# Transformer trunk: gated recurrence, attention with forget gates, gated feed-forward, norms

A Trainium2 kernel in Tile, and a series of changes to it. Each change is traced through the code, then its result is given.

The kernel normalises eight 128-row tiles of x, forms recurrence, merge-gate, query and key projections, runs causal attention per head, merges, and ends with a gated feed-forward part and a per-layer gate. Most fp32 operands are split into a high and a low part, mostly by `split`, and each contraction step is three matmuls into a PSUM bank; the paired projections go through `winograd`, which needs seven operand blocks. Nearly all SBUF data are views: `fv` into `f_mem`, `sv` and `blk` into `r_mem` slots 0 to 6 or the separate slots 7, 8 and 9, with offsets counted in 256 elements. `Ring` rotates places inside these views, `Feed` and `Weights` load ahead, and DRAM scratch tiles carry intermediates. Tile orders every pair of accesses to the same bytes, at least one of them a write, as the code lists them, so correctness rests on a place being rewritten only after its last reader in code order.

## The inputs

The reference program's inputs, by name, type and shape:

~~~text
x: float32 [1, 1024, 1024]
p: float32 [1, 1, 1024, 256]
ln_in_g: float32 [1024]
ln_in_b: float32 [1024]
w_in: float32 [1, 1024, 7176]
b_forget: float32 [1, 8]
conv_w: float32 [1, 4, 1024]
conv_b: float32 [1, 1024]
rg_w_a: float32 [1, 8, 128, 128]
rg_b_a: float32 [1, 1024]
rg_w_x: float32 [1, 8, 128, 128]
rg_b_x: float32 [1, 1024]
rg_lambda: float32 [1, 1024]
w_branch_att: float32 [1, 1024, 1024]
w_branch_rnn: float32 [1, 1024, 1024]
b_merge: float32 [1, 2, 1024]
w_out: float32 [1, 1024, 1024]
ln_mix_g: float32 [1, 1024]
ln_mix_b: float32 [1, 1024]
w_ffn_in: float32 [1, 1024, 5632]
w_ffn_out: float32 [1, 2816, 1024]
ln_ffn_g: float32 [1, 1024]
ln_ffn_b: float32 [1, 1024]
w_ple: float32 [1, 256, 1024]
w_ple_gate: float32 [1, 1024, 1024]
b_ple_gate: float32 [1, 1024]
ln_ple_g: float32 [1, 1024]
ln_ple_b: float32 [1, 1024]
~~~

## The kernel

This version passes the check below. Parts that the changes do not touch are left out, as marked.

~~~python
import math
from collections import deque
import concourse.bass as bass
import concourse.tile as tile
from concourse import mybir
from concourse.masks import make_identity
from concourse._compat import with_exitstack
F32 = mybir.dt.float32
F32R = mybir.dt.float32r
AF = mybir.ActivationFunctionType
ALU = mybir.AluOpType
P = 128
S = 1024
D = 1024
KC = D // P
NT = S // P
H = 8
DFF = 2816
NF = DFF // P
EPS = 1e-5
ALPHA = float(2 ** 0.25)
VW = 344
GC = math.sqrt(2.0 / math.pi)
GB = 0.044715
MASK = -(2.0 ** 126)
GROUPS = ((0, 8), (8, 8), (16, 6))
def pair_ops(pairs, ahead):
    ops = []
    for a, _ in pairs[:ahead]:
        ops += [(0, a), (1, a)]
    for n, (a, b) in enumerate(pairs):
        nxt = pairs[n + ahead][0] if n + ahead < len(pairs) else None
        ops += [("S1", a, b), ("S2", a, b), ("S4", a, b)]
        ops += [(0, nxt)] if nxt is not None else []
        ops.append(("S3", a, b))
        ops += [(1, nxt)] if nxt is not None else []
        ops.append(("n", b))
    return ops
class Weights:
    def __init__(self, nc, temp):
        self.nc, self.temp = nc, temp
        self.srcs, self.ops, self.last, self.order = [], [], {}, []
        self.entries, self.raw_slots, self.raw, self.ready, self.taken = [], [], {}, [], []
        self.n, self.loaded, self.prepped, self.retired, self.wanted, self.given = 0, 0, -1, set(), 0, []
    def add(self, src):
        self.srcs.append(src)
        return len(self.srcs) - 1
    def extend(self, ops):
        for op in ops:
            for r in op[1:]:
                if r not in self.last:
                    self.order.append(r)
                self.last[r] = len(self.ops)
            self.ops.append(op)
    def plain(self, src):
        r = self.add(src)
        self.extend([(0, r), (1, r)])
# ... lines 58 to 65 left out
    def half(self, r, i):
        t = self.raw[r][0]
        w = t.shape[1] // 2
        return t[:, i * w:(i + 1) * w]
    def src(self, n):
        k, *rs = self.ops[n]
        if k in (0, 1, "n"):
            return self.half(rs[0], 0 if k == 0 else 1)
        return {"S1": self.temp, "S2": self.temp, "S3": self.half(rs[0], 0), "S4": self.half(rs[0], 1)}[k]
# ... lines 75 to 118 left out
    def free(self, n):
        self.entries += [s for s in self.taken[:n] if s[0] not in self.retired]
        self.taken = self.taken[n:]
        self.fill()
    def give(self, n):
        self.wanted = n
    def retire(self, slot):
        self.retired.add(slot)
        self.entries = [e for e in self.entries if e[0] != slot]
class Feed:
    def __init__(self, nc, ring, items, depth):
        self.nc, self.ring, self.items, self.depth, self.raws = nc, ring, deque(items), depth, deque()
# ... lines 131 to 139 left out
    def step(self):
        self.load()
        raw, use = self.raws.popleft()
        use(raw)
        self.load()
class Ring:
    def __init__(self, make, n, first=()):
        self.make, self.n, self.i, self.first = make, n, 0, list(first)
    def __call__(self):
        if self.first:
            return self.first.pop(0)
        self.i += 1
        return self.make((self.i - 1) % self.n)
@with_exitstack
def trunk(ctx, tc, A, out):
    nc = tc.nc
    const = ctx.enter_context(tc.tile_pool(name="const", bufs=1))
    ps = ctx.enter_context(tc.tile_pool(name="ps", bufs=1, space=bass.MemoryType.PSUM))
    dram = ctx.enter_context(tc.tile_pool(name="dram", bufs=1, space=bass.MemoryType.DRAM))
    sm = ctx.enter_context(tc.tile_pool(name="sm", bufs=4))
    mem = ctx.enter_context(tc.tile_pool(name="mem", bufs=1))
    def scratch(name, *shape):
        return dram.tile(list(shape), F32, name=name)
# ... lines 163 to 169 left out
    def psum(i=None):
        if i is None:
            i = banks[0]
            banks.rotate(-1)
        return ps.tile([P, 512], F32, tag=f"b{i}", name="bank")
    def use_banks(ids):
        banks.clear()
        banks.extend(ids)
    r_mem = mem.tile([P, 112 * 256], F32R, name="r_mem")
    g_mem = mem.tile([P, 640], F32R, name="g_mem")
    f_mem = mem.tile([P, 10880], F32, name="f_mem")
    flex = {}
    def retype(i, dt):
        size = 8 if isinstance(i, str) else 16
        flex[i] = mem.tile([P, size * 256], dt, tag=f"s{i}", name=f"s{i}")
# ... lines 185 to 192 left out
    def fv(off, *shape):
        return view(f_mem, off, shape)
    def sv(s, off, *shape):
        if s == 9:
            return view(flex["9a" if off < 8 else "9b"], off % 8, shape)
        return view(flex[s], off, shape) if s in flex else view(r_mem, 16 * s + off, shape)
    def blk(s):
        return sv(s, 0, 4, 512), sv(s, 8, 4, 512)
    def entries(s):
        return [(s, sv(s, 4 * i, D)) for i in range(4)]
    def split(hi, lo, src):
        nc.scalar.copy(hi, src)
        nc.vector.tensor_tensor(lo, src, hi.bitcast(F32), op=ALU.subtract)
    def xs_of(slots):
        def x(k, t):
            hi, lo = blk(slots[2 * t + k // 4])
            return hi[:, k % 4, :], lo[:, k % 4, :]
        return x
    def toks_of(slots, i):
        x, o = xs_of(slots), i % 4 * P
        return [tuple(a[:, o:o + P] for a in x(k, i // 4)) for k in range(KC)]
    def mm3(bank, w, x, first, last):
        nc.tensor.matmul(bank, lhsT=w[0], rhs=x[0], start=first, stop=False)
        nc.tensor.matmul(bank, lhsT=w[0], rhs=x[1], start=False, stop=False)
        nc.tensor.matmul(bank, lhsT=w[1], rhs=x[0], start=False, stop=last)
# ... lines 218 to 228 left out
    def ent(es):
        def w(k):
            e = es[k // 4]
            o = k % 4 * P
            return e[:, o:o + P], e[:, 512 + o:512 + o + P]
        return w
    def w_gemm(x):
        b = gemm_fm(ent(W.take(2)), x, KC)
        W.free(2)
        return b
# ... lines 239 to 259 left out
    def hook():
        if tasks:
            tasks.popleft()()
    def winograd(pairs, blocks, ahead, prologue, new_tile):
        B11, B21, T1, T2, B22, T3, T4 = blocks
        X = {}
        def p1(n):
            X[n] = psum(n % 3)
            product(X[n], B11, True)
        def p2(n):
            y = psum(3)
            product(y, B21, True)
            pairs[n].c11(X[n], y)
        for n in range(ahead):
            p1(n)
            prologue()
            p2(n)
            prologue()
        for n, pr in enumerate(pairs):
            x, z = X.pop(n), psum(4)
            product(z, T1, True)
            pr.p5(z)
            hook()
            product(x, T2, False)
            hook()
            product(z, B22, False)
            pr.c12(x, z)
            hook()
            if n + ahead < len(pairs):
                p1(n + ahead)
                hook()
            if n + 1 == len(pairs):
                w, v, u3 = psum((n + 1) % 3), psum((n + 2) % 3), new_tile()
                product(w, T3, True)
                product(v, T4, True)
                nc.scalar.copy(u3, w)
                nc.vector.tensor_tensor(u3, x, u3, op=ALU.add)
                pr.c22(u3)
                hook()
                nc.vector.tensor_tensor(u3, v, u3, op=ALU.add)
                pr.c21(u3)
                hook()
                break
            product(x, T3, False)
            pr.c22(x)
            hook()
            if n + ahead < len(pairs):
                p2(n + ahead)
                hook()
            product(x, T4, False)
            pr.c21(x)
            hook()
    def norm_stats(st):
        mv = sm.tile([P, 2], F32, tag="mv", name="mv")
        nc.vector.bn_aggr(out=mv, in_=st)
        ve = sm.tile([P, 1], F32, tag="ve", name="ve")
        nc.gpsimd.tensor_scalar(ve, mv[:, 1:2], 1.0, EPS, op0=ALU.mult, op1=ALU.add)
        rs = sm.tile([P, 1], F32, tag="rs", name="rs")
        nc.gpsimd.tensor_tensor(rs, ve, mhalf, op=ALU.pow)
        return rs, mv[:, 0:1]
    def layer_norm(y, g, b, on_act=False):
        st = sm.tile([P, 2, 6], F32, tag="st", name="st")
        for i in range(2):
            nc.vector.bn_stats(out=st[:, i, :], in_=y[:, i * 512:(i + 1) * 512])
        rs, mu = norm_stats(st)
        if on_act:
            nmr = sm.tile([P, 1], F32, tag="nmr", name="nmr")
            nc.gpsimd.tensor_scalar(nmr, mu, rs, -1.0, op0=ALU.mult, op1=ALU.mult)
            nc.scalar.activation(out=y, in_=y, func=AF.Identity, bias=nmr, scale=rs)
        else:
            nc.vector.tensor_scalar(y, y, mu, rs, op0=ALU.subtract, op1=ALU.mult)
        for eng, sl in ((nc.vector, slice(0, 512)), (nc.gpsimd, slice(512, D))):
            eng.tensor_tensor(y[:, sl], y[:, sl], g[:, sl], op=ALU.mult)
            eng.tensor_tensor(y[:, sl], y[:, sl], b[:, sl], op=ALU.add)
    def to_fm(src, s, o):
        pt = psum()
        for j in range(4):
            nc.tensor.transpose(pt[:, j * P:(j + 1) * P], src[:, j * P:(j + 1) * P], ident)
        hi, lo = blk(s)
        split(hi[:, :, o:o + P], lo[:, :, o:o + P], pt.rearrange("p (j t) -> p j t", j=4))
    def halves(y):
        return y[:, :512], y[:, 512:]
    def late_sums(y, j):
        (y1, y2), (y3, y4) = halves(y[j]), halves(y[j + 4])
        nc.vector.tensor_tensor(y3, y4, y3, op=ALU.subtract)
        nc.vector.tensor_tensor(y1, y3, y1, op=ALU.add)
        nc.gpsimd.tensor_tensor(y2, y1, y2, op=ALU.subtract)
    def late_tasks(y, T3, T4):
        def task(j):
            def run():
                to_fm(halves(y[j + 4])[0], T3, j * P)
                to_fm(halves(y[j])[1], T4, j * P)
            return run
        tasks.extend(task(j) for j in range(4))
    def log_sigmoid(t, x, res):
        e, d, z, z2, q = t
        nc.scalar.activation(out=e, in_=x, func=AF.Abs)
        nc.scalar.activation(out=e, in_=e, func=AF.Exp, scale=-1.0)
        nc.vector.tensor_scalar(d, e, 2.0, None, op0=ALU.add)
        nc.vector.reciprocal(d, d)
        nc.vector.tensor_tensor(z, e, d, op=ALU.mult)
        nc.vector.tensor_tensor(z2, z, z, op=ALU.mult)
        nc.vector.tensor_scalar(q, z2, 1.0 / 19.0, None, op0=ALU.mult)
        for c in (17, 15, 13, 11, 9, 7, 5, 3):
            nc.vector.scalar_tensor_tensor(q, q, 1.0 / c, z2, op0=ALU.add, op1=ALU.mult)
        nc.vector.scalar_tensor_tensor(q, q, 1.0, z, op0=ALU.add, op1=ALU.mult)
        nc.vector.tensor_scalar(d, x, 0.0, None, op0=ALU.min)
        nc.vector.scalar_tensor_tensor(res, q, -2.0, d, op0=ALU.mult, op1=ALU.add)
    for i, dt in ((7, F32R), (8, F32R), ("9a", F32), ("9b", F32)):
        retype(i, dt)
    hs = (0, 1, 2, 3)
    rows = [fv(18.75, D), fv(24.5, D)]
    g, b = fv(10.75, D), fv(14.75, D)
    for row, nm in zip(rows, ("ln_in_g", "ln_in_b")):
        nc.scalar.dma_start(row[0:1], A[nm])
    x_tile = Ring(lambda i: sv(9, 4 * i, D), 4)
    xts = []
    def load_x(i):
        xt = x_tile()
        nc.sync.dma_start(xt, A["x"][i * P:(i + 1) * P, :])
        xts.append(xt)
    v_raw = Ring(lambda i: fv(5.375 * i, 4, VW), 2)
    def load_v(c):
        raws = []
        for q in range(2):
            raws.append(v_raw())
            nc.sync.dma_start(raws[q], A["w_v"][c, :, 4 * q:4 * q + 4, :])
        return raws
    def v_view(n):
        o = 64 + 21.5 * n
        return view(r_mem, o, (KC, VW)), view(r_mem, o + 10.75, (KC, VW))
    def split_v_weights(n, raws):
        hi, lo = v_view(n)
        for q, raw in enumerate(raws):
            split(hi[:, 4 * q:4 * q + 4, :], lo[:, 4 * q:4 * q + 4, :], raw)
    ple_raw = Ring(lambda i: fv(30.5 + 4 * i, 2, 512), 3)
    ple_op = {}
    def load_ple(m, t):
        raw = ple_raw()
        nc.sync.dma_start(raw, A[("pT", "w_ple")[m]][:, :, t * 512:(t + 1) * 512])
        return raw
    def split_ple(m, t, raw):
        ple_op[m, t] = hi, lo = sv(8 - m, 8 * t, 2, 512), sv(8 - m, 8 * t + 4, 2, 512)
        split(hi, lo, raw)
    pw_tile = Ring(lambda i: fv(30.5 + 2 * ((i + 2) % 6), 512), 6)
    def ple(t, n):
        (xh, xl), (wh, wl) = ple_op[0, t], ple_op[1, n]
        for i in range(4):
            sl = slice(i * P, (i + 1) * P)
            bk = gemm_tm([(xh[:, k, sl], xl[:, k, sl]) for k in range(2)],
                         [[(wh[:, k, :], wl[:, k, :])] for k in range(2)], (512,))[0]
            pw = pw_tile()
            nc.scalar.mul(pw, bk, 0.5)
            r0 = t * 512 + i * P
            nc.scalar.dma_start(pw_dram[r0:r0 + P, n * 512:(n + 1) * 512], pw)
    warm = const.tile([P, 1], F32, name="warm")
    nc.vector.memset(warm, 0.0)
    nc.scalar.copy(warm, warm)
    p_raws = [load_ple(0, 0), load_ple(1, 0)]
    load_x(0)
    p_raws.append(load_ple(1, 1))
    ident = const.tile([P, P], F32, name="ident")
    make_identity(nc, ident)
    mhalf = const.tile([P, 1], F32, name="mhalf")
    nc.gpsimd.memset(mhalf, -0.5)
    for row, t in zip(rows, (g, b)):
        nc.gpsimd.partition_broadcast(t, row[0:1])
    bm = const.tile([P, 2, KC], F32, name="bm")
    cw = const.tile([P, 4, KC], F32, name="cw")
    cvec = const.tile([P, 4, KC], F32, name="cvec")
    bfg = const.tile([P, H], F32, name="bfg")
    sp4, sp8, ns4, ls8 = (const.tile([P, KC], F32, name=n) for n in ("sp4", "sp8", "ns4", "ls8"))
    hb = const.tile([P, 2, KC], F32, name="hb")
    hm = const.tile([P, 2, KC], F32, name="hm")
    ctok = const.tile([P, NT, H], F32, name="ctok")
    ls_tmp = [fv(22.875 + 0.25 * i, NT * H) for i in range(7)]
    fl, lf = (t.rearrange("p (i h) -> p i h", h=H) for t in ls_tmp[5:])
    W = Weights(nc, fv(28.5, 512))
    W.entries = entries(8)
    W.raw_slots = [fv(30.5 + 4 * i, D) for i in range(3)]
    def flat(w):
        return w.rearrange("p k n -> p (k n)")
    mix_order = [(m, n) for n in range(KC) for m in ("rx", "ga", "q")]
    for i in (0, -4):
        mix_order[i], mix_order[i + 1] = mix_order[i + 1], mix_order[i]
    pair_of = {"rx": "ry", "ga": "gb", "q": "k"}
    W.extend(pair_ops([tuple(W.add(flat(A["w_" + a][n])) for a in (m, pair_of[m])) for m, n in mix_order], 1))
    for nm in ("w_br", "w_ba"):
        for n in range(KC):
            W.plain(flat(A[nm][n]))
    W.extend(pair_ops([tuple(W.add(flat(A[m][n])) for m in ("w_fg", "w_fu")) for n in range(NF)], 2))
    def norm(i):
        layer_norm(xts[i], g, b, on_act=True)
        nc.sync.dma_start(h_dram[i * P:(i + 1) * P, :], xts[i])
        for q in range(2):
            to_fm(xts[i][:, q * 512:(q + 1) * 512], hs[2 * (i // 4) + q], i % 4 * P)
    vt_tile = Ring(lambda i: fv(18.75 + 1.375 * i, VW), 3)
    def v_part(n, c, i):
        hi, lo = v_view(n)
        bank = gemm_tm(toks_of(hs, i), [[(hi[:, k, :], lo[:, k, :])] for k in range(KC)], (VW,))[0]
        vt = vt_tile()
        nc.scalar.copy(vt, bank[:, :VW])
        w = min(VW, D - c * VW)
        nc.scalar.dma_start(v_dram[i * P:(i + 1) * P, c * VW:c * VW + w], vt[:, :w])
        if w < VW:
            nc.vector.tensor_tensor(fl[:, i, :], vt[:, w:], bfg, op=ALU.add)
    split_ple(0, 0, p_raws[0])
    p_raws.append(load_ple(0, 1))
    raws = load_v(2)
    for i in range(1, 4):
        load_x(i)
    for t, src in ((bm, A["b_merge"]), (cw, A["conv_w"]), (cvec, A["rvec"]), (bfg, A["b_forget"].partition_broadcast(P))):
        nc.sync.dma_start(t, src)
    split_ple(1, 0, p_raws[1])
    split_ple(1, 1, p_raws[2])
    norm(0)
    split_ple(0, 1, p_raws[3])
    for t in range(2):
        for n in range(2):
            ple(t, n)
    split_v_weights(0, raws)
    raws = load_v(0)
    norm(1)
    for i in range(NT):
        if i + 4 < NT:
            load_x(i + 4)
        if 1 <= i < NT - 1:
            norm(i + 1)
        v_part(0, 2, i)
        if i == 1:
            split_v_weights(1, raws)
            raws = load_v(1)
        if i >= 2:
            v_part(1, 0, i - 2)
    split_v_weights(0, raws)
# ... lines 495 to 505 left out
    lfT, cT, ones8 = (sv(7, 4 * i, S)[:H] for i in range(3))
    nc.gpsimd.memset(ones8, 1.0)
    v_part(0, 1, 0)
    for q in range(2):
        pt = psum()
        for j in range(4):
            nc.tensor.transpose(pt[:H, j * P:(j + 1) * P], lf[:, q * 4 + j, :], ident)
        nc.vector.tensor_copy(lfT[:, q * 512:(q + 1) * 512], pt[:H, :])
    nc.vector.tensor_tensor_scan(cT, ones8, lfT, 0.0, op0=ALU.mult, op1=ALU.add)
    nc.sync.dma_start(c_dram, cT)
    v_part(0, 1, 1)
    v_part(0, 1, 2)
    pt = psum()
    for i in range(NT):
        nc.tensor.transpose(pt[:, i * H:(i + 1) * H], cT[:, i * P:(i + 1) * P], ident[:H, :H])
    nc.vector.tensor_copy(ctok.rearrange("p i h -> p (i h)"), pt[:, :NT * H])
    hB = (0, 1, 6, 5, 3, 4, 2)
    hh = [fv(4 * i, D) for i in range(4)] + [sv(7, 4 * i, D) for i in range(4)]
    for j in range(4):
        for i in (j, j + 4):
            nc.sync.dma_start(hh[i], h_dram[i * P:(i + 1) * P, :])
    t_tile = Ring(lambda i: fv(24.5 + 2 * i, 512), 2)
    def first_sum(y, j, T1):
        t = t_tile()
        nc.gpsimd.tensor_tensor(t, halves(y[j + 4])[0], halves(y[j])[0], op=ALU.subtract)
        to_fm(t, T1, j * P)
# ... lines 532 to 543 left out
    class Recurrence:
        def __init__(self, n):
            self.n = n
        def c11(self, x, y):
            nc.scalar.copy(rx[:, 3:515], y)
            nc.vector.tensor_tensor(rx[:, 3:515], x, rx[:, 3:515], op=ALU.add)
        def p5(self, z):
            nc.scalar.copy(ur, z)
        def c12(self, x, z):
            nc.scalar.copy(rx[:, 515:], z)
            nc.vector.tensor_tensor(rx[:, 515:], x, rx[:, 515:], op=ALU.add)
            tasks.extend([self.conv1, self.conv2, self.conv3])
        def c22(self, x):
            nc.vector.tensor_tensor(ur, x, ur, op=ALU.add)
        def c21(self, x):
            self.ry = x, ur
            tasks.extend([self.gelu1, self.gate_a, self.gate_x, self.decay, self.root, self.scan, self.put])
# ... lines 561 to 566 left out
        def tap(self, j):
            nc.vector.scalar_tensor_tensor(xc, rx[:, j:j + S], cw[:, j, self.n:self.n + 1], xc, op0=ALU.mult, op1=ALU.add)
        def conv2(self):
            self.tap(1)
            self.tap(0)
        def conv3(self):
            split(*xc_halves, xc)
            split(gh, gl, g_raw)
        def gelu1(self):
            self.sq = [sq_tile(), sq_tile()]
            for sq, ry in zip(self.sq, self.ry):
                nc.scalar.activation(out=sq, in_=ry, func=AF.Square)
                nc.vector.scalar_tensor_tensor(sq, sq, 1.0 / GB, ry, op0=ALU.add, op1=ALU.mult)
# ... lines 580 to 585 left out
        def gate_a(self):
            self.gate(0, ta)
            for sq in self.sq:
                nc.scalar.activation(out=sq, in_=sq, func=AF.Tanh, scale=GC * GB)
        def gate_x(self):
            self.gate(1, ti)
            for sq, ry in zip(self.sq, self.ry):
                nc.vector.scalar_tensor_tensor(sq, sq, 1.0, ry, op0=ALU.add, op1=ALU.mult)
# ... lines 594 to 599 left out
        def root(self):
            nc.vector.scalar_tensor_tensor(a2, a2, 1.0, ta, op0=ALU.add, op1=ALU.mult)
            nc.scalar.activation(out=a2, in_=a2, func=AF.Sqrt, scale=0.25)
        def scan(self):
            nc.vector.tensor_tensor(ti, ti, a2, op=ALU.mult)
            nc.vector.tensor_tensor_scan(a2, xc, ti, 0.0, op0=ALU.mult, op1=ALU.add)
        def put(self):
            n = self.n
            for sq, t in zip(self.sq, range(2)):
                sl = slice(t * 512, (t + 1) * 512)
                nc.vector.scalar_tensor_tensor(sq, sq, 0.5, a2[:, sl], op0=ALU.mult, op1=ALU.mult)
                nc.sync.dma_start(rnn_dram[n * P:(n + 1) * P, sl], sq)
    def dst(t, n, c):
        return t[n * P:(n + 1) * P, c * 512:(c + 1) * 512]
    class MergeGates:
        def __init__(self, n):
            self.n = n
        def put(self, m, t, o, src):
            nc.scalar.activation(out=o, in_=src, func=AF.Tanh, bias=hm[:, m, self.n:self.n + 1], scale=0.5)
            nc.scalar.dma_start(dst((ga_dram, gb_dram)[m], self.n, t), o)
        def first(self, x, y, t):
            o = o_tile()
            nc.scalar.copy(o, y)
            nc.vector.tensor_tensor(o, x, o, op=ALU.add)
            self.put(0, t, o, o)
        def c11(self, x, y):
            self.first(x, y, 0)
        def p5(self, z):
            self.u = o_tile()
            nc.scalar.copy(self.u, z)
        def c12(self, x, z):
            self.first(x, z, 1)
        def c22(self, x):
            nc.vector.tensor_tensor(self.u, x, self.u, op=ALU.add)
            self.put(1, 1, self.u, self.u)
        def c21(self, x):
            self.put(1, 0, o_tile(), x)
            if self.n == KC - 1:
                tasks.extend(attention_start)
    qscale = 1.0 / math.sqrt(P)
    class QueryKey:
        def __init__(self, n):
            self.n = n
        def query(self, x, y, t):
            o = o_tile()
            nc.scalar.mul(o, y, qscale)
            nc.vector.scalar_tensor_tensor(o, x, qscale, o, op0=ALU.mult, op1=ALU.add)
            nc.sync.dma_start(dst(q_dram, self.n, t), o)
        def c11(self, x, y):
            self.query(x, y, 0)
        def p5(self, z):
            self.u = o_tile()
            nc.scalar.copy(self.u, z)
        def c12(self, x, z):
            self.query(x, z, 1)
        def c22(self, x):
            nc.vector.tensor_tensor(self.u, x, self.u, op=ALU.add)
            nc.sync.dma_start(dst(k_dram, self.n, 1), self.u)
# ... lines 658 to 677 left out
    def more_entries():
        retype(7, F32R)
        W.entries += entries(7)
        W.fill()
        nc.gpsimd.memset(rx[:, 0:3], 0.0)
    rs = (5, 4, 3, 2)
    rnx = xs_of(rs)
    V, CB, PR, QK = {}, {}, {}, {}
# ... lines 686 to 703 left out
    def first_operands():
        use_banks([3, 5, 6, 7])
        feed.step()
        feed.step()
# ... lines 708 to 715 left out
    def use_v(h):
        def use(raw):
            V[h] = sv(1, 8, NT, P), sv(1, 12, NT, P)
            split(*V[h], raw.rearrange("p (j d) -> p j d", d=P))
        return use
    def use_r(k):
        def use(raw):
            for t in range(2):
                split(*rnx(k, t), raw[:, t * 512:(t + 1) * 512])
        return use
    def row(t, n):
        return t[n * P:(n + 1) * P, :]
# ... lines 728 to 732 left out
    for s, (h, c) in enumerate(steps):
# ... lines 734 to 736 left out
        if h + 1 < H:
            plan[s] += q_items(h + 1) if c == 1 else v_items(h + 1) if c == 3 else []
        items = items + plan[s]
    feed = Feed(nc, Ring(lambda i: sv(9, 4 * i, S), 2), items, 2)
    def load_c(h, row):
        nc.sync.dma_start(row, c_dram[h, :])
        CB[h] = cb_tile()
        nc.gpsimd.partition_broadcast(CB[h], row)
    def scores(h, c):
        L = 256 * (c + 1)
        mx = sm.tile([P, 2], F32, tag="mx", name="mx")
        scs = []
        for r in range(2):
            i = 2 * c + r
            q = [a[:, i % 4 * P:(i % 4 + 1) * P] for a in QK[h, 0, i // 4]]
            sc = sc_tile()
            for s0, w in ((0, L),) if L <= 512 else ((0, 512), (512, L - 512)):
                bk = psum()
                k = [a[:, :w] for a in QK[h, 1, s0 // 512]]
                nc.tensor.matmul(bk[:, :w], lhsT=q[0], rhs=k[0], start=True, stop=False)
                if s0 + w == L:
                    nc.tensor.matmul(bk[:, w - 256:w], lhsT=identr, rhs=maskr[:, r, :], start=False, stop=False)
                nc.tensor.matmul(bk[:, :w], lhsT=q[0], rhs=k[1], start=False, stop=False)
                nc.tensor.matmul(bk[:, :w], lhsT=q[1], rhs=k[0], start=False, stop=True)
                nc.vector.tensor_tensor_reduce(out=sc[:, s0:s0 + w], in0=bk[:, :w], in1=CB[h][:, s0:s0 + w],
                                               op0=ALU.subtract, op1=ALU.max, scale=1.0,
                                               scalar=mx[:, r:r + 1] if s0 else MASK, accum_out=mx[:, r:r + 1])
            scs.append(sc)
        ct = ctok[:, 2 * c:2 * c + 2, h]
        nm = sm.tile([P, 2], F32, tag="nm", name="nm")
        nc.vector.tensor_tensor(mx, mx, ct, op=ALU.add)
        nc.vector.tensor_tensor(nm, ct, mx, op=ALU.subtract)
        rsum = sm.tile([P, 2], F32, tag="rsum", name="rsum")
        for r, sc in enumerate(scs):
            nc.scalar.activation(out=sc[:, :L], in_=sc[:, :L], func=AF.Exp, bias=nm[:, r:r + 1],
                                 accum_out=rsum[:, r:r + 1])
        rinv = sm.tile([P, 2], F32, tag="rinv", name="rinv")
        nc.vector.reciprocal(rinv, rsum)
        for r, sc in enumerate(scs):
            nc.gpsimd.tensor_scalar(sc[:, :L], sc[:, :L], rinv[:, r:r + 1], 1.0, op0=ALU.mult, op1=ALU.mult)
        PR[h, c] = scs
    def probs_t(h, c):
        nj = 2 * (c + 1)
        pth, ptl = pt_tile()
        for r, sc in enumerate(PR.pop((h, c))):
            for j0 in range(0, nj, 4):
                m = min(4, nj - j0)
                bk = psum()
                for j in range(m):
                    nc.tensor.transpose(bk[:, j * P:(j + 1) * P], sc[:, (j0 + j) * P:(j0 + j + 1) * P], ident)
                bv = bk[:, :m * P].rearrange("p (j t) -> p j t", j=m)
                split(pth[:, j0:j0 + m, r * P:(r + 1) * P], ptl[:, j0:j0 + m, r * P:(r + 1) * P], bv)
        return pth, ptl
    def pv(h, c, pth, ptl):
        nj = 2 * (c + 1)
        vh, vl = V[h]
        o = psum()
        for j in range(nj):
            mm3(o[:, :256], (vh[:, j, :], vl[:, j, :]), (pth[:, j, :], ptl[:, j, :]), j == 0, j == nj - 1)
        ob = ob_tile()
        nc.scalar.copy(ob, o[:, :256])
        nc.scalar.dma_start(at_dram[h * P:(h + 1) * P, c * 256:(c + 1) * 256], ob)
    br_w = []
    def br_unit(u):
        n, t = divmod(u, 2)
        tg = tg_tile()
        nc.sync.dma_start(tg, dst(gb_dram, n, t))
        if t == 0:
            br_w[:] = W.take(2)
        bk = gemm_fm(ent(br_w), rnx, KC, (t,))[0]
        if t == 1:
            W.free(2)
        nc.vector.scalar_tensor_tensor(tg, tg, 1.0, bk, op0=ALU.add, op1=ALU.mult)
        nc.gpsimd.dma_start(dst(tb_dram, n, t), tg)
    br_at = {6 + int(u * 26 / 12): u for u in range(12)}
    classes = {"rx": Recurrence, "ga": MergeGates, "q": QueryKey}
    winograd([classes[m](n) for m, n in mix_order], hB, 1, t2_blocks, lambda: fv(24, 512))
    assert not tasks
    use_banks(range(8))
    for s, (h, c) in enumerate(steps):
        if s in br_at:
            br_unit(br_at[s])
        pt = probs_t(h, c)
        if s + 2 < len(steps):
            scores(*steps[s + 2])
        pv(h, c, *pt)
        for _ in plan[s]:
            feed.step()
# ... lines 825 to 828 left out
    def use_at(k):
        def use(raw):
            for t in range(2):
                split(*atx(k, t), raw[:, t * 512:(t + 1) * 512])
        return use
    ar_tile = Ring(lambda i: sv(9, 4 * i, S) if i < 2 else fv(12 + 4 * (i - 2), S), 6)
    feed = Feed(nc, ar_tile, [(row(at_dram, k), use_at(k)) for k in range(KC)], 6)
    feed.load()
# ... lines 837 to 845 left out
    def use_wo(n, q, j):
        def use(raw):
            hi, lo = blk(wos[n, q])
            split(hi[:, j:j + 2, :], lo[:, j:j + 2, :], raw.rearrange("p (k n) -> p k n", k=2))
        return use
    def wo_src(n, q, j):
        r0 = q * 512 + j * P
        return A["w_out"][r0:r0 + 2 * P, n * 512:(n + 1) * 512].rearrange("(k p) n -> p k n", p=P)
    wo_feed = Feed(nc, Ring(lambda i: fv(16 + 4 * i, D), 3),
                   [(wo_src(n, q, j), use_wo(n, q, j)) for n in range(2) for q in range(2) for j in (0, 2)], 3)
    gt_tile = Ring(lambda i: fv(4 * i, D), 4)
    def load_gates(n):
        r = []
        for t in range(2):
            gt = gt_tile()
            nc.sync.dma_start(gt[:, :512], dst(ga_dram, n, t))
            nc.sync.dma_start(gt[:, 512:], dst(tb_dram, n, t))
            r.append(gt)
        return r
    nxt = load_gates(0)
    for n in range(KC):
# ... lines 867 to 872 left out
        for t in range(2):
# ... lines 874 to 877 left out
            nc.scalar.mul(mh, gt[:, :512], 0.5)
            nc.vector.scalar_tensor_tensor(ml, gt[:, :512], 0.5, mh.bitcast(F32), op0=ALU.mult, op1=ALU.subtract)
    retype(7, F32)
    yy = [sv(7, 4 * i, D) for i in range(4)] + [fv(4 * i, D) for i in range(4)]
    for i in range(NT):
        nc.sync.dma_start(yy[i], h_dram[i * P:(i + 1) * P, :])
    def w_out(i, n):
        hl = [blk(wos[n, q]) for q in range(2)]
        bk = gemm_tm(toks_of(mgs, i), [[tuple(a[:, k % 4, :] for a in hl[k // 4])] for k in range(KC)], (512,))[0]
        sl = slice(n * 512, (n + 1) * 512)
        nc.vector.scalar_tensor_tensor(yy[i][:, sl], yy[i][:, sl], ALPHA, bk, op0=ALU.mult, op1=ALU.add)
    def h2_norm(i):
        layer_norm(yy[i], g, b, on_act=True)
        nc.sync.dma_start(h2_dram[i * P:(i + 1) * P, :], yy[i])
    fB = (5, 4, 9, 3, 0, 1, 6)
    wo_feed.step()
    wo_feed.step()
    for i in range(4):
        w_out(i, 0)
        if i < 2:
            wo_feed.step()
            wo_feed.step()
        if i == 2:
            g, b = fv(16, D), fv(20, D)
            nc.gpsimd.dma_start(g, A["ln_mix_g"].partition_broadcast(P))
            nc.gpsimd.dma_start(b, A["ln_mix_b"].partition_broadcast(P))
    for i in range(4):
        w_out(i, 1)
        h2_norm(i)
    for i in range(4, NT):
        w_out(i, 0)
        for q in range(2):
            to_fm(yy[i - 4][:, q * 512:(q + 1) * 512], fB[q], (i - 4) * P)
    t_tile = Ring(lambda i: fv(24.5 + 2 * i, 512), 2)
    def early_blocks(j):
        first_sum(yy, j, fB[2])
        to_fm(halves(yy[j + 4])[1], fB[4], j * P)
    for i in range(4, NT):
        w_out(i, 1)
        h2_norm(i)
        if i > 4:
            early_blocks(i - 5)
    g1_tile = Ring(lambda i: fv(2 * i, 512), 3, [fv(16, 512), fv(18, 512)])
    g2_tile = Ring(lambda i: fv(6 + 2 * i, 512), 2, [sv(7, 4, 512)])
    u_tile = Ring(lambda i: fv(10, 512), 1, [sv(7, 0, 512)])
    class GatedUnit:
        def __init__(self, n):
            self.n = n
        def silu(self, o, x, y):
            nc.scalar.copy(o, y)
            nc.vector.tensor_tensor(o, x, o, op=ALU.add)
            nc.scalar.activation(out=o, in_=o, func=AF.Silu)
            return o
        def c11(self, x, y):
            self.g1 = self.silu(g1_tile(), x, y)
        def p5(self, z):
            self.u = u_tile()
            nc.scalar.copy(self.u, z)
            tasks.extend(ffn_tasks.get(self.n, ()))
        def c12(self, x, z):
            self.g2 = self.silu(g2_tile(), x, z)
        def c22(self, x):
            nc.vector.tensor_tensor(self.u, x, self.u, op=ALU.add)
        def put(self, t, o):
            nc.sync.dma_start(act_dram[4 * t:4 * t + 4, :, self.n, :].rearrange("i p t -> p i t"),
                          o.rearrange("p (i t) -> p i t", i=4))
        def c21(self, x):
            nc.gpsimd.tensor_tensor(self.g2, self.g2, self.u, op=ALU.mult)
            self.put(1, self.g2)
            nc.vector.tensor_tensor(self.g1, self.g1, x, op=ALU.mult)
            self.put(0, self.g1)
    w_raws = {}
    def load_w(g, ids):
        f0, nf = GROUPS[g]
        places = [sv(7, 4 * i, D) for i in range(4)] + [fv(12, D), fv(16, D)] * (nf == 8) + W.given
        for i in ids:
            if i < nf:
                w_raws[i] = places[i]
                nc.sync.dma_start(w_raws[i], A["w_ffn_out"][(f0 + i) * P:(f0 + i + 1) * P, :])
    oB = (5, 4, 9, 3, 0, 1, 6)
    def fill_block(g, m, js=None):
        nk = GROUPS[g][1] // 2
        hi, lo = blk(oB[m])
        for j in range(nk) if js is None else js:
            (w1, w2), (w3, w4) = halves(w_raws[j]), halves(w_raws[nk + j])
            src = (w1, w3, w1, w1, w4, w2, w3)[m]
            if m in (2, 3, 5, 6):
                x, y = {2: (w2, w1), 3: (w4, w1), 5: (w4, w2), 6: (w1, w3)}[m]
                nc.gpsimd.tensor_tensor(src, x, y, op=ALU.subtract)
            split(hi[:, j, :], lo[:, j, :], src)
    ffn_tasks = {NF - 6: [lambda: load_w(0, range(6)), lambda: W.give(1)],
                 NF - 3: [lambda: W.give(2)],
# ... lines 970 to 973 left out
    def ffn_prologue():
        j = pending.popleft()
        if j < 3:
            late_sums(yy, j)
            to_fm(halves(yy[j])[0], fB[3], j * P)
            return
        early_blocks(3)
        late_sums(yy, 3)
        to_fm(halves(yy[3])[0], fB[3], 3 * P)
        late_tasks(yy, fB[5], fB[6])
        W.raw_slots += [fv(24, D), fv(20, D)]
        W.entries += entries(2)
    acts = [[W.add(act_dram[i, :, f0:f0 + nf, :]) for i in range(NT)] for f0, nf in GROUPS]
    for a in acts:
        for j in range(4):
            W.extend([(0, a[j]), (1, a[j]), ("S1", a[j], a[j + 4]), ("S2", a[j], a[j + 4]), ("S4", a[j], a[j + 4]),
                      ("n", a[j + 4]), ("S3", a[j], a[j + 4])])
    winograd([GatedUnit(n) for n in range(NF)], fB, 2, ffn_prologue, g1_tile)
    assert not tasks
    use_banks(range(8))
    q_tile = Ring(lambda i: fv(2 * i, 512), 6)
    load_w(1, range(8))
    yy = [fv(12, D)] + [sv(7, 4 * i, D) for i in range(3)] + [fv(16, D)] + [fv(4 * i, D) for i in range(3)]
    def quads(gi, j):
        return [yy[i][:, n * 512:(n + 1) * 512] if gi == 2 else q_tile() for i in (j, j + 4) for n in range(2)]
    def load_quad(gi, j, m, q):
        i, n = j + 4 * (m // 2), m % 2
        nc.sync.dma_start(q, h2_dram[i * P:(i + 1) * P, n * 512:(n + 1) * 512] if gi == 0 else y_dram[i][n])
    gate_k = lambda k: (sv(oB[k // 2], 8 * (k % 2), D), sv(oB[k // 2], 8 * (k % 2) + 4, D))
    def use_gate(k):
        return lambda raw: split(*gate_k(k), raw)
# ... lines 1005 to 1008 left out
    for gi, (f0, nf) in enumerate(GROUPS):
# ... lines 1010 to 1014 left out
        for j in range(4):
# ... lines 1016 to 1021 left out
            def add(q, bank):
                if gi == 0 and id(q) not in begun:
                    nc.vector.scalar_tensor_tensor(q, q, ALPHA, bank, op0=ALU.mult, op1=ALU.add)
                else:
                    nc.vector.tensor_tensor(q, q, bank, op=ALU.add)
                begun.add(id(q))
            def put(m):
                if gi < 2:
                    i, n = j + 4 * (m // 2), m % 2
                    nc.sync.dma_start(y_dram[i][n], qs[m])
            def after(m):
                if not last:
                    return
                if gi < 2:
                    fill_block(gi + 1, m)
                elif m < 4:
                    g_feed.step()
                    g_feed.step()
            product(bx, oB[0], True, nk)
            add(q11, bx)
            after(0)
            product(by, oB[1], True, nk)
            add(q11, by)
            put(0)
            after(1)
            product(bz, oB[2], True, nk)
            add(q22, bz)
            after(2)
            product(bx, oB[3], False, nk)
            add(q12, bx)
            after(3)
            product(bz, oB[4], False, nk)
            add(q12, bz)
            put(1)
            after(4)
            product(bv, oB[6], True, nk)
            add(q21, bv)
            product(bx, oB[5], False, nk)
            add(q21, bx)
            put(2)
            add(q22, bx)
            put(3)
            after(5)
            after(6)
            if gi == 2:
                for i in (j, j + 4):
                    layer_norm(yy[i], g, b, on_act=True)
        if gi == 0:
            load_w(2, range(8))
    g, b = W.given
    nc.gpsimd.dma_start(g, A["ln_ple_g"].partition_broadcast(P))
    nc.gpsimd.dma_start(b, A["ln_ple_b"].partition_broadcast(P))
    retype(8, F32)
    e_tile = Ring(lambda i: sv(8, 4 * i, D), 3)
    pw_tile = Ring(lambda i: spare[i], 3)
    h3_tile = Ring(lambda i: (sv(oB[4], 8 * i, KC, P), sv(oB[4], 8 * i + 4, KC, P)), 2)
    use_banks(range(8))
    def h3_of(i):
        hi, lo = h3_tile()
        for q in range(2):
            pt = psum()
            for j in range(4):
                k = 4 * q + j
                nc.tensor.transpose(pt[:, j * P:(j + 1) * P], yy[i][:, k * P:(k + 1) * P], ident)
            split(hi[:, 4 * q:4 * q + 4, :], lo[:, 4 * q:4 * q + 4, :], pt.rearrange("p (j t) -> p j t", j=4))
        pw = pw_tile()
        nc.sync.dma_start(pw, pw_dram[i * P:(i + 1) * P, :])
        return hi, lo, pw
    order = [0, 4, 1, 5, 2, 6, 3, 7]
    nxt = h3_of(order[0])
    for n_, i in enumerate(order):
        hi, lo, pw = nxt
        last = n_ == NT - 1
        if not last:
            nxt = h3_of(order[n_ + 1])
        e = e_tile()
        st = sm.tile([P, 2, 6], F32, tag="st", name="st")
        for ns in (((0,), (1,)) if last else ((0, 1),)):
            bk = gemm_tm([(hi[:, k, :], lo[:, k, :]) for k in range(KC)],
                         [[tuple(a[:, n * 512:(n + 1) * 512] for a in gate_k(k)) for n in ns] for k in range(KC)],
# ... lines 1102 to 1105 left out
            sl = slice(ns[0] * 512, (ns[-1] + 1) * 512)
            nc.scalar.activation(out=e[:, sl], in_=e[:, sl], func=AF.Tanh, scale=0.5)
            nc.vector.scalar_tensor_tensor(e[:, sl], e[:, sl], 1.0, pw[:, sl], op0=ALU.add, op1=ALU.mult)
            nc.vector.scalar_tensor_tensor(e[:, sl], yy[i][:, sl], ALPHA, e[:, sl], op0=ALU.mult, op1=ALU.add)
            for n in ns:
                nc.vector.bn_stats(out=st[:, n, :], in_=e[:, n * 512:(n + 1) * 512])
# ... lines 1112 to 1120 left out
    def blocks(w):
        k, n = w.shape
        return np.ascontiguousarray(w.reshape(k // P, P, n // P, P).transpose(2, 1, 0, 3))
# ... lines 1124 to 1138 left out
    def cols(a):
        return np.ascontiguousarray(a.reshape(-1, KC, P).transpose(2, 0, 1))
# ... lines 1141 to 1147 left out
def kernel(**inputs):
# ... lines 1149 to 1152 left out
    for name, a in _layout(inputs).items():
        arrays[f"in_{name}"] = a
        A[name] = nc.dram_tensor(f"in_{name}", a.shape, mybir.dt.from_np(a.dtype), kind="ExternalInput").ap()
    out = nc.dram_tensor("out_0", (S, D), F32, kind="ExternalOutput").ap()
# ... lines 1157 to 1161 left out
~~~

## The check

Each version is built for the chip and then run in the instruction-level simulator with its race detector on. The run must end, and the outputs must be finite and agree with the reference within bounds. A version can fail by a data race (a PSUM bank conflict among them), a semaphore race, a deadlock, NaN or inf, wrong values, a read of memory that it has not written, or a refusal by the build. The simulator fills memory that was never written with NaN and refuses most reads of bytes that still belong to an earlier tile. Tile gives a tile its slot at its first write; tiles of one tag take their slots in the order in which the code first writes them, while other ready work may be reordered; a deadlock over slots is found when the kernel is built.

## Change 1, to the kernel above

~~~diff
--- before.py
+++ after.py
@@ -368,7 +368,7 @@
     for i, dt in ((7, F32R), (8, F32R), ("9a", F32), ("9b", F32)):
         retype(i, dt)
     hs = (0, 1, 2, 3)
-    rows = [fv(18.75, D), fv(24.5, D)]
+    rows = [fv(0, D), fv(18.75, D)]
     g, b = fv(10.75, D), fv(14.75, D)
     for row, nm in zip(rows, ("ln_in_g", "ln_in_b")):
         nc.scalar.dma_start(row[0:1], A[nm])
@@ -392,7 +392,7 @@
         hi, lo = v_view(n)
         for q, raw in enumerate(raws):
             split(hi[:, 4 * q:4 * q + 4, :], lo[:, 4 * q:4 * q + 4, :], raw)
-    ple_raw = Ring(lambda i: fv(30.5 + 4 * i, 2, 512), 3)
+    ple_raw = Ring(lambda i: fv(30.5 + 4 * i if i < 3 else 24.5, 2, 512), 4)
     ple_op = {}
     def load_ple(m, t):
         raw = ple_raw()
@@ -412,12 +412,12 @@
             nc.scalar.mul(pw, bk, 0.5)
             r0 = t * 512 + i * P
             nc.scalar.dma_start(pw_dram[r0:r0 + P, n * 512:(n + 1) * 512], pw)
-    warm = const.tile([P, 1], F32, name="warm")
+    warm = fv(28.5, 1)
     nc.vector.memset(warm, 0.0)
     nc.scalar.copy(warm, warm)
     p_raws = [load_ple(0, 0), load_ple(1, 0)]
     load_x(0)
-    p_raws.append(load_ple(1, 1))
+    p_raws += [load_ple(1, 1), load_ple(0, 1)]
     ident = const.tile([P, P], F32, name="ident")
     make_identity(nc, ident)
     mhalf = const.tile([P, 1], F32, name="mhalf")
~~~

This change moves the `rows` buffers, gives `ple_raw` a fourth place at 24.5, loads `ple` operand (0, 1) earlier while keeping the later load, and places `warm` in `f_mem`. Two things are to be checked: whether the remaining `p_raws.append(load_ple(0, 1))` writes only bytes whose readers are done, and whether `warm` at `fv(28.5, 1)` shares no bytes with data live at that time.

`ple_raw` now has four places: 30.5, 34.5, 38.5 and 24.5, each 4 units long. The first four loads take them in turn, so `p_raws[3]` is operand (0, 1) at 24.5, and `split_ple(0, 1, p_raws[3])` reads it there. The remaining append is the fifth call and returns to 30.5. Its line follows `split_ple(0, 0, p_raws[0])`, the only reader of the old bytes, so Tile holds the load behind that split. Nothing reads the fifth copy; `pw_tile` later overwrites 30.5 and 32.5 in code order.

The rows have left 24.5 for 0 to 4 and 18.75 to 22.75. Both are read by `partition_broadcast` before `load_v(2)` writes from 0 and before `vt_tile` writes from 18.75, and `b` ends at 18.75.

`warm` is one column at 28.5. The fourth `ple_raw` place covers 24.5 up to, but not including, 28.5. The next owner of that column is `fv(28.5, 512)`, the temp of `W`, which is created after `nc.scalar.copy(warm, warm)`, the last use of `warm`. No live byte is shared.

Verdict: it passes the check.

Result: the version passed the check.

## Change 2, to the kernel above

~~~diff
--- before.py
+++ after.py
@@ -904,19 +904,21 @@
     for i in range(4):
         w_out(i, 1)
         h2_norm(i)
-    for i in range(4, NT):
-        w_out(i, 0)
-        for q in range(2):
-            to_fm(yy[i - 4][:, q * 512:(q + 1) * 512], fB[q], (i - 4) * P)
     t_tile = Ring(lambda i: fv(24.5 + 2 * i, 512), 2)
     def early_blocks(j):
         first_sum(yy, j, fB[2])
-        to_fm(halves(yy[j + 4])[1], fB[4], j * P)
-    for i in range(4, NT):
-        w_out(i, 1)
-        h2_norm(i)
-        if i > 4:
-            early_blocks(i - 5)
+        late_sums(yy, j)
+        to_fm(halves(yy[j])[0], fB[3], j * P)
+    blocks_at = {(7, 0): (0, 1), (7, 1): (2,)}
+    for i, n in ((4, 0), (5, 0), (6, 0), (4, 1), (5, 1), (7, 0), (6, 1), (7, 1)):
+        w_out(i, n)
+        if n:
+            h2_norm(i)
+        else:
+            for q in range(2):
+                to_fm(yy[i - 4][:, q * 512:(q + 1) * 512], fB[q], (i - 4) * P)
+        for j in blocks_at.get((i, n), ()):
+            early_blocks(j)
     g1_tile = Ring(lambda i: fv(2 * i, 512), 3, [fv(16, 512), fv(18, 512)])
     g2_tile = Ring(lambda i: fv(6 + 2 * i, 512), 2, [sv(7, 4, 512)])
     u_tile = Ring(lambda i: fv(10, 512), 1, [sv(7, 0, 512)])
@@ -954,7 +956,7 @@
             if i < nf:
                 w_raws[i] = places[i]
                 nc.sync.dma_start(w_raws[i], A["w_ffn_out"][(f0 + i) * P:(f0 + i + 1) * P, :])
-    oB = (5, 4, 9, 3, 0, 1, 6)
+    oB = (5, 4, 9, 0, 3, 1, 6)
     def fill_block(g, m, js=None):
         nk = GROUPS[g][1] // 2
         hi, lo = blk(oB[m])
~~~

This change reorders the `w_out` calls for the second four row tiles, makes `early_blocks` run `late_sums` and fill `fB[3]` instead of `fB[4]`, and swaps two slots in `oB`. Two things are to be checked: whether `late_sums` is applied exactly once per `j` across `early_blocks` and `ffn_prologue`, and whether `fB[4]` holds the second halves of `yy[4]` to `yy[7]` before `product` reads it.

`early_blocks(0)`, `early_blocks(1)` and `early_blocks(2)` now call `late_sums(yy, j)`. `ffn_prologue` is unchanged: its `j < 3` branch calls `late_sums(yy, j)` again, and its last branch calls `early_blocks(3)` and then `late_sums(yy, 3)`. Each j therefore gets two passes. The first sets y3 to y4 - y3 and y1 to y1 + y4 - y3. The second turns y3 back into its original value and y1 into y1 + y4. The closing `to_fm(halves(yy[j])[0], fB[3], j * P)` then stores y1 + y4 where the scheme needs y1 + y4 - y3, and `late_tasks` takes its two blocks from the same altered halves.

`winograd` unpacks `fB` so that `B22` is `fB[4]`, slot 0. The diff removes `to_fm(halves(yy[j + 4])[1], fB[4], j * P)` and adds no call that fills `fB[4]`, so in every pair before the last `product(z, B22, False)` multiplies what an earlier phase left there.

The doubled sums are met first, because `product(x, T2, False)` stands before `product(z, B22, False)`. Every access is ordered, so all 22 gated units finish with wrong numbers.

Verdict: it gives wrong values.

Result: the version gave wrong values.

~~~text
output 0 (1, 1024, 1024): relative error 1.163e+00 (under 2e-2 is asked for); farthest at (0, 94, 819): 260.94122314453125 for -96.09275817871094
~~~

## Change 3, on top of change 1

This one passes the check and is taken as given; later changes start from it.

~~~diff
--- before.py
+++ after.py
@@ -317,17 +317,18 @@
         rs = sm.tile([P, 1], F32, tag="rs", name="rs")
         nc.gpsimd.tensor_tensor(rs, ve, mhalf, op=ALU.pow)
         return rs, mv[:, 0:1]
-    def layer_norm(y, g, b, on_act=False):
+    def layer_norm(y, g, b, alone=False):
         st = sm.tile([P, 2, 6], F32, tag="st", name="st")
         for i in range(2):
             nc.vector.bn_stats(out=st[:, i, :], in_=y[:, i * 512:(i + 1) * 512])
         rs, mu = norm_stats(st)
-        if on_act:
-            nmr = sm.tile([P, 1], F32, tag="nmr", name="nmr")
-            nc.gpsimd.tensor_scalar(nmr, mu, rs, -1.0, op0=ALU.mult, op1=ALU.mult)
-            nc.scalar.activation(out=y, in_=y, func=AF.Identity, bias=nmr, scale=rs)
-        else:
-            nc.vector.tensor_scalar(y, y, mu, rs, op0=ALU.subtract, op1=ALU.mult)
+        if alone:
+            nc.vector.scalar_tensor_tensor(y, y, mu, g, op0=ALU.subtract, op1=ALU.mult)
+            nc.vector.scalar_tensor_tensor(y, y, rs, b, op0=ALU.mult, op1=ALU.add)
+            return
+        nmr = sm.tile([P, 1], F32, tag="nmr", name="nmr")
+        nc.gpsimd.tensor_scalar(nmr, mu, rs, -1.0, op0=ALU.mult, op1=ALU.mult)
+        nc.scalar.activation(out=y, in_=y, func=AF.Identity, bias=nmr, scale=rs)
         for eng, sl in ((nc.vector, slice(0, 512)), (nc.gpsimd, slice(512, D))):
             eng.tensor_tensor(y[:, sl], y[:, sl], g[:, sl], op=ALU.mult)
             eng.tensor_tensor(y[:, sl], y[:, sl], b[:, sl], op=ALU.add)
@@ -412,7 +413,7 @@
             nc.scalar.mul(pw, bk, 0.5)
             r0 = t * 512 + i * P
             nc.scalar.dma_start(pw_dram[r0:r0 + P, n * 512:(n + 1) * 512], pw)
-    warm = fv(28.5, 1)
+    warm = const.tile([P, 1], F32, name="warm")
     nc.vector.memset(warm, 0.0)
     nc.scalar.copy(warm, warm)
     p_raws = [load_ple(0, 0), load_ple(1, 0)]
@@ -449,7 +450,7 @@
             W.plain(flat(A[nm][n]))
     W.extend(pair_ops([tuple(W.add(flat(A[m][n])) for m in ("w_fg", "w_fu")) for n in range(NF)], 2))
     def norm(i):
-        layer_norm(xts[i], g, b, on_act=True)
+        layer_norm(xts[i], g, b)
         nc.sync.dma_start(h_dram[i * P:(i + 1) * P, :], xts[i])
         for q in range(2):
             to_fm(xts[i][:, q * 512:(q + 1) * 512], hs[2 * (i // 4) + q], i % 4 * P)
@@ -464,7 +465,6 @@
         if w < VW:
             nc.vector.tensor_tensor(fl[:, i, :], vt[:, w:], bfg, op=ALU.add)
     split_ple(0, 0, p_raws[0])
-    p_raws.append(load_ple(0, 1))
     raws = load_v(2)
     for i in range(1, 4):
         load_x(i)
@@ -887,7 +887,7 @@
         sl = slice(n * 512, (n + 1) * 512)
         nc.vector.scalar_tensor_tensor(yy[i][:, sl], yy[i][:, sl], ALPHA, bk, op0=ALU.mult, op1=ALU.add)
     def h2_norm(i):
-        layer_norm(yy[i], g, b, on_act=True)
+        layer_norm(yy[i], g, b, i == NT - 1)
         nc.sync.dma_start(h2_dram[i * P:(i + 1) * P, :], yy[i])
     fB = (5, 4, 9, 3, 0, 1, 6)
     wo_feed.step()
@@ -904,19 +904,20 @@
     for i in range(4):
         w_out(i, 1)
         h2_norm(i)
-    for i in range(4, NT):
-        w_out(i, 0)
-        for q in range(2):
-            to_fm(yy[i - 4][:, q * 512:(q + 1) * 512], fB[q], (i - 4) * P)
     t_tile = Ring(lambda i: fv(24.5 + 2 * i, 512), 2)
     def early_blocks(j):
         first_sum(yy, j, fB[2])
         to_fm(halves(yy[j + 4])[1], fB[4], j * P)
-    for i in range(4, NT):
-        w_out(i, 1)
-        h2_norm(i)
-        if i > 4:
-            early_blocks(i - 5)
+    blocks_at = {(7, 0): (0, 1), (7, 1): (2,)}
+    for i, n in ((4, 0), (5, 0), (6, 0), (4, 1), (5, 1), (7, 0), (6, 1), (7, 1)):
+        w_out(i, n)
+        if n:
+            h2_norm(i)
+        else:
+            for q in range(2):
+                to_fm(yy[i - 4][:, q * 512:(q + 1) * 512], fB[q], (i - 4) * P)
+        for j in blocks_at.get((i, n), ()):
+            early_blocks(j)
     g1_tile = Ring(lambda i: fv(2 * i, 512), 3, [fv(16, 512), fv(18, 512)])
     g2_tile = Ring(lambda i: fv(6 + 2 * i, 512), 2, [sv(7, 4, 512)])
     u_tile = Ring(lambda i: fv(10, 512), 1, [sv(7, 0, 512)])
@@ -1065,7 +1066,7 @@
             after(6)
             if gi == 2:
                 for i in (j, j + 4):
-                    layer_norm(yy[i], g, b, on_act=True)
+                    layer_norm(yy[i], g, b)
         if gi == 0:
             load_w(2, range(8))
     g, b = W.given
~~~

## Change 4, on top of change 3

~~~diff
--- before.py
+++ after.py
@@ -335,9 +335,10 @@
     def to_fm(src, s, o):
         pt = psum()
         for j in range(4):
-            nc.tensor.transpose(pt[:, j * P:(j + 1) * P], src[:, j * P:(j + 1) * P], ident)
+            last = nc.tensor.transpose(pt[:, j * P:(j + 1) * P], src[:, j * P:(j + 1) * P], ident)
         hi, lo = blk(s)
         split(hi[:, :, o:o + P], lo[:, :, o:o + P], pt.rearrange("p (j t) -> p j t", j=4))
+        return last.ins
     def halves(y):
         return y[:, :512], y[:, 512:]
     def late_sums(y, j):
@@ -453,7 +454,8 @@
         layer_norm(xts[i], g, b)
         nc.sync.dma_start(h_dram[i * P:(i + 1) * P, :], xts[i])
         for q in range(2):
-            to_fm(xts[i][:, q * 512:(q + 1) * 512], hs[2 * (i // 4) + q], i % 4 * P)
+            last = to_fm(xts[i][:, q * 512:(q + 1) * 512], hs[2 * (i // 4) + q], i % 4 * P)
+        return last
     vt_tile = Ring(lambda i: fv(18.75 + 1.375 * i, VW), 3)
     def v_part(n, c, i):
         hi, lo = v_view(n)
@@ -472,14 +474,17 @@
         nc.sync.dma_start(t, src)
     split_ple(1, 0, p_raws[1])
     split_ple(1, 1, p_raws[2])
-    norm(0)
     split_ple(0, 1, p_raws[3])
-    for t in range(2):
-        for n in range(2):
-            ple(t, n)
+    ple(0, 0)
+    ple(0, 1)
+    begun = norm(0)
     split_v_weights(0, raws)
     raws = load_v(0)
-    norm(1)
+    with tc.issue_after(begun):
+        ple(1, 0)
+    begun = norm(1)
+    with tc.issue_after(begun):
+        ple(1, 1)
     for i in range(NT):
         if i + 4 < NT:
             load_x(i + 4)
~~~

This change makes `to_fm` and `norm` return their last transpose, moves `ple(0, 0)` and `ple(0, 1)` ahead of `norm(0)`, and ties `ple(1, 0)` and `ple(1, 1)` behind `norm(0)` and `norm(1)` with `issue_after`. Two things are to be checked: whether the added edges to `begun` form no cycle with the reuse of `psum` banks, and whether the `ple_op` operands and `pw_tile` buffers stay free of other writers until the later `ple` calls finish.

Each `psum()` call makes a tile of tag `b{i}` in a pool with `bufs=1`, and tiles of one tag are first written in code order. `begun` is the last transpose of `norm(0)`, then of `norm(1)`; each edge leads from it to PE instructions traced after it. The transposes of `norm(0)` need two banks last held by `ple(0, 0)` or `ple(0, 1)`. `nc.scalar.mul(pw, bk, 0.5)` frees those, and the DMA to `pw_dram` frees its `pw_tile` place. None of these waits for `ple(1, 0)` or `ple(1, 1)`. Edges and bank waits all point forward in the code, so they form no cycle.

`ple_op` lies in slots 8 and 7, and `pw_tile` covers `f_mem` from 30.5 to 42.5. The writers that change sides with a `ple` call are these: both `norm` calls, which write `xts` in slot 9 and `hs` slots 0 and 1; `split_v_weights(0, raws)`, which writes `r_mem` from 64 to 85.5; and `load_v(0)`, which writes `f_mem` from 0 to 10.75. None meets the operands or the output places. Both calls still stand before the row loop, so any later writer of slots 7 or 8 waits for their matmuls.

Verdict: it passes the check.

Result: the version passed the check.
